# A change to a kernel

A Trainium2 kernel in Tile. Each change is traced through the code before it is run; then its result is given, and at the end why.

## The inputs

From the reference program:

~~~python
D_MODEL = 1024
BATCH = 1
SEQ = 128
DEPTH = 2
DEC_BATCH = 1
DEC_SEQ = 256
PAST_LEN = 128
GRID_W = 64
HEAD_DIM = 64
D_MIX = D_MODEL
GROUP_W = D_MIX // 4
H_A = GROUP_W // HEAD_DIM
H_B = GROUP_W // HEAD_DIM
KV_B = H_B // 2
H_C = GROUP_W // HEAD_DIM
KV_C = H_C // 2
D_HY = GROUP_W
HY_ORDER = 2
HY_IN = (HY_ORDER + 1) * D_HY
SHORT_CONV = 3
FILTER_EMB = 33
FILTER_FW = 64
HY_FAST_DECAY = 0.3
HY_SLOW_DECAY = 1.5
HY_TARGET = 0.01
D_FF = 256 * ((8 * D_MODEL // 3 + 255) // 256)
N_MOD = 9
MLSTM_CHUNK = 64
Q_BLOCK = 128
WINDOW = 128
ROPE_BASE = 10000.0
EPS = 1e-6
IN_SIZES = (GROUP_W, GROUP_W, GROUP_W, GROUP_W, 2 * H_A, 2 * H_A,
            GROUP_W, KV_B * HEAD_DIM, KV_B * HEAD_DIM,
            GROUP_W, KV_C * HEAD_DIM, KV_C * HEAD_DIM,
            HY_IN)
N_IN = sum(IN_SIZES)
F32 = jnp.float32
kernel_name = 'hybrid_diffusion_trunk_step'
_first_inputs = setup_inputs
_narrow_inputs = setup_inputs
~~~

The reference program's inputs, by name, type and shape:

~~~text
x_prompt: float32 [1, 128, 1024]
x_sample: float32 [1, 256, 1024]
state_mlstm_C: float32 [1, 2, 2, 4, 64, 64]
state_mlstm_n: float32 [1, 2, 2, 4, 64]
state_mlstm_m: float32 [1, 2, 2, 4]
cache_gattn_k: float32 [1, 2, 128, 2, 64]
cache_gattn_v: float32 [1, 2, 128, 2, 64]
cache_swa_k: float32 [1, 2, 128, 2, 64]
cache_swa_v: float32 [1, 2, 128, 2, 64]
c: float32 [1, 1024]
c_ctx: float32 [1024]
w_ada: float32 [2, 1024, 9216]
b_ada: float32 [2, 9216]
g_ff1: float32 [2, 1024]
w1_gate: float32 [2, 1024, 2816]
w1_up: float32 [2, 1024, 2816]
w1_down: float32 [2, 2816, 1024]
g_mix: float32 [2, 1024]
w_in: float32 [2, 1024, 2832]
b_gates: float32 [2, 16]
g_mlstm: float32 [2, 256]
g_qnorm: float32 [2, 64]
g_knorm: float32 [2, 64]
sinks: float32 [2, 4]
conv_w: float32 [2, 3, 768]
conv_b: float32 [2, 768]
filt_w1: float32 [2, 33, 64]
filt_b1: float32 [2, 64]
filt_w2: float32 [2, 64, 64]
filt_b2: float32 [2, 64]
filt_w3: float32 [2, 64, 256]
filt_b3: float32 [2, 256]
filt_freq: float32 [2, 64]
hyena_bias: float32 [2, 256]
w_out: float32 [2, 1024, 1024]
g_ff2: float32 [2, 1024]
w2_gate: float32 [2, 1024, 2816]
w2_up: float32 [2, 1024, 2816]
w2_down: float32 [2, 2816, 1024]
g_final: float32 [1024]
~~~

## The kernel

This version passes the check below. Parts that the changes do not touch are left out, as marked.

~~~python
import math
from contextlib import ExitStack
import numpy as np
import concourse.bass as bass
import concourse.tile as tile
from concourse import mybir
from concourse._compat import with_exitstack
F32 = mybir.dt.float32
F32R = mybir.dt.float32r
BF16 = mybir.dt.bfloat16
I32 = mybir.dt.int32
AF = mybir.ActivationFunctionType
ALU = mybir.AluOpType
AX = mybir.AxisListType
P = 128
DM = 1024
KD = DM // P
NP_, NS = 128, 256
NT = NP_ + NS
DEPTH = 2
# ... lines 21 to 23 left out
HD = 64
EPS = 1e-6
NEG = -1.0e30
CW = 256
KC = 4
WCH = KC * CW
# ... lines 30 to 32 left out
C_AQ, C_AK, C_AV, C_AO, C_AI, C_BQ, C_BK, C_CQ, C_CK, C_DU = 0, 256, 512, 768, 1024, 1040, 1296, 1552, 1808, 2064
# ... lines 34 to 83 left out
def trunk_kernel(ctx: ExitStack, tc: tile.TileContext, I: dict, C: dict, O: list):
    nc = tc.nc
    V, S, G, T = nc.vector, nc.scalar, nc.gpsimd, nc.tensor
    const = ctx.enter_context(tc.tile_pool(name="const", bufs=1))
    xp = ctx.enter_context(tc.tile_pool(name="xp", bufs=1))
    wst = ctx.enter_context(tc.tile_pool(name="wst", bufs=4))
    whi = ctx.enter_context(tc.tile_pool(name="whi", bufs=4))
    wlo = ctx.enter_context(tc.tile_pool(name="wlo", bufs=4))
# ... lines 92 to 96 left out
    def mm(name):
        return pmm.tile([P, 512], F32, tag="mm", name=name)
    def small(name):
        return psm.tile([P, 512], F32, tag="sm", name=name)
    def bc(ap, shape):
        return ap.to_broadcast(shape)
# ... lines 103 to 126 left out
    def col(name, i=0, n=1):
        g, r = rows[name]
        return ctile[g][:, r + i:r + i + n]
# ... lines 130 to 135 left out
    ident = cload("ident", [P, P], C["ident"], eng=nc.scalar)
# ... lines 137 to 155 left out
    def residual_in(acc, sqs):
        cols_c()
        S.activation(out=sc[:, :, 0], in_=col("c_ctx", 0, 8), func=AF.Silu)
        S.activation(out=sc[:, :, 1], in_=col("c", 0, 8), func=AF.Silu)
        for b in range(3):
            tb = slice(b * P, (b + 1) * P)
# ... lines 162 to 177 left out
        V.tensor_scalar(out=yi, in0=ai, scalar1=1, scalar2=None, op0=ALU.logical_shift_right)
        V.tensor_scalar(out=yi, in0=yi, scalar1=-1.0, scalar2=float(0x5F3759DF), op0=ALU.mult, op1=ALU.add)
        for _ in range(3):
# ... lines 181 to 184 left out
    def weights(src, nk, ncol, name, paired=False):
        return weights_split(weights_load(src, nk, ncol, name, paired), nk, ncol, name)
    def weights_load(src, nk, ncol, name, paired=False):
        n = nk * ncol
        st = wst.tile([P, WCH], F32, tag="wst", name="st_" + name)
        out = st[:, :n].rearrange("p (k f) -> p k f", k=nk)
        if paired:
            for kv in range(2):
                nc.sync.dma_start(out=out[kv * 64:kv * 64 + 64], in_=src.rearrange("(kv g d) f -> kv d g f", kv=2, g=2)[kv])
        else:
            nc.sync.dma_start(out=out, in_=src.rearrange("(k p) f -> p k f", p=P))
        return st
    split_ins = []
    def weights_split(st, nk, ncol, name):
        n = nk * ncol
        hi = whi.tile([P, WCH], F32R, tag="whi", name="hi_" + name)
        lo = wlo.tile([P, WCH], F32R, tag="wlo", name="lo_" + name)
# ... lines 202 to 204 left out
    def prod3(out, lh, ll, rh, rl, start, stop):
        T.matmul(out, lhsT=lh, rhs=rh, start=start, stop=False)
        T.matmul(out, lhsT=lh, rhs=rl, start=False, stop=False)
        T.matmul(out, lhsT=ll, rhs=rh, start=False, stop=stop)
    def split(src, hi, lo):
        S.copy(hi, src)
        V.tensor_tensor(out=lo, in0=src, in1=hi.bitcast(F32), op=ALU.subtract)
# ... lines 212 to 219 left out
        V.tensor_tensor(out=mp, in0=sums.rearrange("p (k s) -> p k s", s=2), in1=bc(badd[:, l, kt:kt + n].unsqueeze(2), [P, n, 2]), op=ALU.add)
        V.tensor_tensor(out=mp, in0=mp, in1=bc(bmul[:, l, kt:kt + n].unsqueeze(2), [P, n, 2]), op=ALU.mult)
# ... lines 222 to 230 left out
    def ada_reduce_now(acc, l, kt, n):
        pm = sm.tile([P, 6], F32, tag="adasum", bufs=2, name="adasum")
        for s in range(2):
            pt = small(f"ada{l}_{kt}")
# ... lines 235 to 239 left out
    def ada_reduce(acc, l, kt, n):
# ... lines 241 to 249 left out
        pt = small(f"ada{l}_{kt}")
# ... lines 251 to 267 left out
    def stager(pair):
        turn = [0]
# ... lines 270 to 275 left out
    class Filler:
        late = []
        def __init__(self, units, stage):
            self.units, self.stage, self.run, self.credit = list(units), stage, [], 0.0
# ... lines 280 to 309 left out
    class Norm:
        def __init__(self, name, l=0, sh=0, scl=0, early=True, pair=0):
            self.name, self.l, self.sh, self.scl, self.early, self.pair = name, l, sh, scl, early, pair
            self.acc = sm.tile([P, NT], F32, tag="sqacc", bufs=1, name="acc" + name)
# ... lines 314 to 333 left out
        def rms_sum(self):
            st = small("st" + self.name)
            for b in range(3):
                tb = slice(b * P, (b + 1) * P)
# ... lines 338 to 362 left out
        def apply_k(self, k):
            t = sm.tile([P, NT], F32, tag="nt", bufs=3, name="nt")
            for s, (t0, n) in enumerate(STREAMS):
                tb, shift = slice(t0, t0 + n), mcol(self.l, self.sh, s, k)
# ... lines 367 to 377 left out
        for s, (t0, n) in enumerate(STREAMS):
# ... lines 379 to 386 left out
    def ffn(l, wg, wu, wd, gate, name, nm, nxt, units, mid=None, last=None, pre=None):
        with pre["pools"] if pre else ExitStack() as pools:
            ht = pre["ht"] if pre else pools.enter_context(tc.tile_pool(name="ht" + name, bufs=2, reuse_waits="tile"))
            ah, al = [], []
            def hid_tiles(i, f0, f1):
                hid = pools.enter_context(tc.tile_pool(name=f"hid{i}{name}", bufs=1, reuse_waits="tile"))
                for f in range(f0, f1):
                    for q, ts in (("h", ah), ("l", al)):
                        ts.append(hid.tile([P, NT], F32R, name=f"a{q}{f}"))
# ... lines 396 to 399 left out
            rd = 8.0 * len(units[1]) / 24 * 1.03
# ... lines 401 to 415 left out
            for j in range(KF // 2):
                early = j == 0
                first = early and pre
# ... lines 419 to 561 left out
        V.tensor_tensor(out=s1, in0=sA, in1=sB, op=ALU.add)
# ... lines 563 to 565 left out
        V.tensor_scalar(out=arg, in0=a1, scalar1=frc, scalar2=None, op0=ALU.mult)
# ... lines 567 to 579 left out
        V.tensor_scalar(out=s2, in0=ps2[:, :NT], scalar1=col("filt_b2"), scalar2=None, op0=ALU.add)
        V.tensor_scalar(out=arg2, in0=s2, scalar1=fr, scalar2=None, op0=ALU.mult)
# ... lines 582 to 604 left out
    def mixer_constants():
        K = {}
        wmask32 = sm.tile([P, 2 * P], F32, tag="nt", bufs=3, name="wmask32")
        nc.gpsimd.dma_start(out=wmask32, in_=C["wmask"])
        K["wmask"] = const.tile([P, 2 * P], BF16, name="wmask")
        tc.keep_in_program_order(S.copy(K["wmask"], wmask32))
        K["ident16"] = const.tile([P, P], BF16, name="ident16")
        tc.keep_in_program_order(S.copy(K["ident16"], ident))
        for nm_, ap, shape in (("gq", I["g_qnorm"], [P, DEPTH, HD]), ("gk", I["g_knorm"], [P, DEPTH, HD]),
                               ("sinks", I["sinks"], [P, DEPTH, 4])):
            K[nm_] = const.tile(shape, F32, name=nm_)
            nc.gpsimd.dma_start(out=K[nm_], in_=ap.partition_broadcast(P))
        tc.keep_in_program_order(V.tensor_scalar(out=K["gq"], in0=K["gq"], scalar1=0.125, scalar2=None, op0=ALU.mult))
        for nm_ in ("bi", "bf", "m0r"):
            K[nm_] = const.tile([GR, DEPTH], F32, name=nm_)
# ... lines 620 to 625 left out
    GR = GB + 4
    def mixer(l, K, nm, nxt, fill):
        win_l = I["w_in"][l]
        mxs = ExitStack()
        mx = mxs.enter_context(tc.tile_pool(name=f"mx{l}", bufs=1, reuse_waits="tile"))
        am = mxs.enter_context(tc.tile_pool(name=f"at{l}", bufs=1, reuse_waits="tile"))
        mes = ExitStack()
        ml = mes.enter_context(tc.tile_pool(name=f"ml{l}", bufs=1, reuse_waits="tile"))
# ... lines 634 to 638 left out
        def tok_major(ps, c0, name):
            for kc in range(0, KD, 2):
# ... lines 641 to 643 left out
                for b in range(3):
                    tb = slice(b * P, (b + 1) * P)
# ... lines 646 to 666 left out
        for i, c0 in enumerate((C_AQ, C_AK)):
# ... lines 668 to 681 left out
        hh, hl = nm.hh, nm.hl
        ch, cl = (wide(2 * nm.pair + i)[:, :, :NT] for i in range(2))
# ... lines 684 to 695 left out
        G.tensor_copy(out=gpad.rearrange("p (k g f) -> p k g f", k=KD, g=4)[:, :, :, 0:4], in_=gw.rearrange("p k (g f) -> p k g f", g=4))
        gwh, gwl = weights_split(gpad, KD, P, f"gates{l}")
        pg = small("gates")
        for k in range(KD):
            prod3(pg[:, :NT], gwh[:, k, :], gwl[:, k, :], hh[k], hl[k], k == 0, k == KD - 1)
# ... lines 701 to 703 left out
        fg, la, Br, ar, Mr = (grow(t) for t in ("E", "E", "nb", "ga", "nb"))
        S.copy(fg, pg[64:64 + GR, :NT])
        V.tensor_scalar(out=fg, in0=fg, scalar1=K["bf"][:, l:l + 1], scalar2=None, op0=ALU.add)
        V.scalar_tensor_tensor(out=la, in0=fg, scalar=-1.0, in1=fg, op0=ALU.mult, op1=ALU.min)
        S.activation(out=la, in_=la, func=AF.Exp)
        S.activation(out=la, in_=la, func=AF.Ln, bias=1.0)
        V.scalar_tensor_tensor(out=fg, in0=fg, scalar=0.0, in1=la, op0=ALU.min, op1=ALU.subtract)
        def scan(o, i, inits, **ops):
            for r in (slice(0, GB), slice(GB, GR)):
                for (t0, n), init in zip(STREAMS, inits):
                    f = lambda t: t[r, t0:t0 + n] if r.start == 0 else t[r, t0:t0 + n][:, ::-1]
                    one = lambda: bc(ones[r, 0:1], [r.stop - r.start, n])
                    V.tensor_tensor_scan(out=f(o), data0=f(i) if o is Mr else one(), data1=f(i), initial=init if isinstance(init, float) else init[r], **ops)
        scan(Br, fg, (0.0, 0.0), op0=ALU.mult, op1=ALU.add)
        V.scalar_tensor_tensor(out=ar, in0=pg[0:GR, :NT], scalar=K["bi"][:, l:l + 1], in1=Br, op0=ALU.add, op1=ALU.subtract)
        scan(Mr, ar, (0.0, K["m0r"][:, l:l + 1]), op0=ALU.max, op1=ALU.max)
# ... lines 720 to 722 left out
        mt, wr = grow("E"), grow("E")
        V.tensor_tensor(out=mt, in0=Mr, in1=Br, op=ALU.add)
# ... lines 725 to 727 left out
        S.activation(out=em, in_=mt, func=AF.Exp, scale=-1.0)
        S.activation(out=wr, in_=Mr, func=AF.Exp, scale=-1.0, bias=K["m0r"][:, l:l + 1])
        pr = small("prow")
        for i, t in enumerate((ar, em, wr)):
            for b in range(3):
                T.transpose(pr[:, (3 * i + b) * GR:(3 * i + b + 1) * GR], t[:, b * P:(b + 1) * P], ident[:GR, :GR])
        gt = mx.tile([P, 3, 3, 8], F32, name="gt")
        prv = pr[:, 0:9 * GR].rearrange("p (i b g) -> p i b g", i=3, b=3)
        for d in range(2):
            for i in range(3):
                S.copy(gt[:, i, :, d * 4:d * 4 + 4], prv[:, i, :, d * GB:d * GB + 4])
        at, emt, wi = gt[:, 0], gt[:, 1], gt[:, 2, 1:3]
        pvo = [mm(f"pvo{b}") for b in range(3)]
# ... lines 741 to 743 left out
        G.memset(va[:, :, :, HD:HD + 1], 1.0)
        for b in range(3):
            S.copy(va[:, b, :, 0:HD], pvo[b][:, 0:256].rearrange("p (h d) -> p h d", h=4))
        for b in range(3):
            S.activation(out=so[:, b, :], in_=pvo[b][:, 256:512], func=AF.Sigmoid)
        V.tensor_tensor(out=so, in0=so, in1=bc(gsml.unsqueeze(1), [P, 3, 256]), op=ALU.mult)
        Cn = ml.tile([P, 2, 2, 2, HD + 1], F32, name="Cn")
        G.memset(Cn, 0.0)
        for d in range(2):
            for par in range(2):
                r = slice(par * 64, par * 64 + 64)
                nc.gpsimd.dma_start(out=Cn[r, :, d, par, 0:HD], in_=I["state_mlstm_C"][0, l, d].rearrange("(hh par) d e -> par d hh e", par=2)[par])
                nc.gpsimd.dma_start(out=Cn[r, :, d, par, HD:HD + 1],
                                    in_=I["state_mlstm_n"][0, l, d].rearrange("(hh par) (d o) -> par d hh o", par=2, o=1)[par],
                                    allow_slow_non_contiguous=True)
        scP = ml.tile([P, 4, P], F32, name="scP")
        for par in range(2):
            pP = small("pP")
            r = slice(par * 64, par * 64 + 64)
            for c in range(2):
                T.matmul(pP[:, c * P:(c + 1) * P], lhsT=qk[r, 2 + c, 0:NP_], rhs=qk[r, c, 0:NP_], start=True, stop=True)
            S.copy(scP[:, par::2, :], pP[:, 0:256].rearrange("p (h t) -> p h t", h=2))
        kS = ml.tile([P, 4, HD], F32, tag="kS", name="kS")
        pk = small("pk")
        for m in range(2):
            T.transpose(pk[:, m * P:(m + 1) * P], qk[:, 2 + m, 0:NP_], ident)
        S.copy(kS, pk[:, 0:256].rearrange("p (h d) -> p h d", h=4))
        kw = ml.tile([P, 2, 4, HD], F32, name="kw")
        hs = ml.tile([P, 3, 256], F32, name="hs")
        inter = [sm.tile([P, 2, 3 * P], F32, tag="adacc", bufs=2, name="inter").rearrange("p a c -> p (a c)")[:, :8 * (HD + 1)]
                 .rearrange("p (d h e) -> p d h e", d=2, h=4) for _ in range(2)]
        for b in range(2):
            for c in range(2):
                pI = small("pI")
                T.matmul(pI[:, :4 * (HD + 1)], lhsT=qk[:, c, (b + 1) * P:(b + 2) * P], rhs=Cn[:, c].rearrange("p d h e -> p (d h e)"), start=True, stop=True)
                V.tensor_tensor(out=inter[b][:, :, 2 * c:2 * c + 2, :], in0=pI[:, :4 * (HD + 1)].rearrange("p (d h e) -> p d h e", d=2, h=2),
                                in1=bc(wi[:, b, :].rearrange("p (d h) -> p d h", d=2)[:, :, 2 * c:2 * c + 2].unsqueeze(3), [P, 2, 2, HD + 1]), op=ALU.mult)
        pSs = {}
        for h in range(4):
            c = h // 2
            if h % 2 == 0:
                for hh_ in (h, h + 1):
                    pSs[hh_] = small("pS")
                for s in range(2):
                    for hh_ in (h, h + 1):
                        r = slice((hh_ % 2) * 64, (hh_ % 2) * 64 + 64)
# ... lines 790 to 793 left out
            for d in range(2):
# ... lines 795 to 797 left out
                E = ml.tile([P, 512], F32, tag="E", bufs=2, name="E")
# ... lines 799 to 801 left out
                def diff(o, i, bias, mask):
                    V.scalar_tensor_tensor(out=o, in0=i, scalar=bias, in1=mask, op0=ALU.subtract, op1=ALU.add)
                two = lambda ap: ap.rearrange("p (b t) -> p b t", b=2)
                diff(E[:, 0:128], nb[:, 0:NP_], a(0), md)
                if d == 0:
                    diff(two(E[:, 128:384]), tsw, a(1), two(cmask[:, 0:256]))
                    diff(E[:, 384:512], nb[:, 256:384], a(2), md)
                else:
                    diff(E[:, 128:256], nb[:, 128:256], a(1), md)
                    diff(two(E[:, 256:512]), tsw, a(2), two(cmask[:, 256:512]))
                S.activation(out=E, in_=E, func=AF.Exp, scale=-1.0)
                V.tensor_scalar(out=kw[:, d, h, :], in0=kS[:, h, :], scalar1=E[:, 127:128] if d == 0 else E[:, 0:1], scalar2=None, op0=ALU.mult)
                V.tensor_tensor(out=E[:, 0:128], in0=scP[:, h, :], in1=E[:, 0:128], op=ALU.mult)
                V.tensor_tensor(out=E[:, 128:512], in0=pS[:, d * 128:d * 128 + 384], in1=E[:, 128:512], op=ALU.mult)
                po = small("poq")
                terms = (((0, 0),), ((1, 256),), ((1, 128), (2, 384))) if d == 0 else (((0, 0),), ((1, 128), (2, 384)), ((2, 256),))
                for b in range(3):
                    for i, (sb, off) in enumerate(terms[b]):
                        T.matmul(po[:, b * 65:(b + 1) * 65], lhsT=E[:, off:off + P], rhs=va[:, sb, h, :], start=(i == 0), stop=(i == len(terms[b]) - 1))
                num = ml.tile([P, 3, HD + 1], F32, tag="num", bufs=2, name="num")
                S.copy(num[:, 0, :], po[:, 0:65])
                for b in range(1, 3):
                    V.tensor_tensor(out=num[:, b, :], in0=po[:, b * 65:(b + 1) * 65], in1=inter[b - 1][:, d, h, :], op=ALU.add)
                den = ml.tile([P, 3], F32, tag="den", bufs=2, name="den")
                V.tensor_tensor(out=den, in0=num[:, :, HD], in1=emt[:, :, g], op=ALU.max)
                V.scalar_tensor_tensor(out=den, in0=num[:, :, HD], scalar=-1.0, in1=den, op0=ALU.mult, op1=ALU.max)
                V.reciprocal(out=den, in_=den)
                hv = hs[:, :, h * HD:(h + 1) * HD]
                if d == 0:
                    V.tensor_tensor(out=hv, in0=num[:, :, 0:HD], in1=bc(den.unsqueeze(2), [P, 3, HD]), op=ALU.mult)
                else:
                    V.tensor_tensor(out=num[:, :, 0:HD], in0=num[:, :, 0:HD], in1=bc(den.unsqueeze(2), [P, 3, HD]), op=ALU.mult)
                    V.tensor_tensor(out=hv, in0=hv, in1=num[:, :, 0:HD], op=ALU.add)
        rh = head_rstd(lambda b: hs[:, b, :], 4, "mh")
        V.tensor_tensor(out=so, in0=so, in1=hs, op=ALU.mult)
        V.tensor_tensor(out=hs.rearrange("p b (h d) -> p (b h) d", h=4), in0=so.rearrange("p b (h d) -> p (b h) d", h=4),
                        in1=bc(rh.rearrange("p b h -> p (b h)").unsqueeze(2), [P, 12, HD]), op=ALU.mult)
        to_cat(hs, 0)
        for d in range(2):
            pc = small("pc")
            for h in range(4):
                T.matmul(pc[:HD, h * 65:(h + 1) * 65], lhsT=kw[:, d, h, :], rhs=va[:, 0, h, :], start=True, stop=True)
            cs = ml.tile([HD, 4, HD + 1], F32, tag="cs" if d == 0 else "kS", name="cs")
            S.copy(cs, pc[:HD, 0:260].rearrange("p (h e) -> p h e", h=4))
            nc.scalar.dma_start(out=O[2][0, l, d].rearrange("h d e -> d h e"), in_=cs[:, :, 0:HD])
            nc.scalar.dma_start(out=O[3][0, l, d].rearrange("h (d o) -> d h o", o=1), in_=cs[:, :, HD:HD + 1], allow_slow_non_contiguous=True)
        QW = 2 * NT
        PAIRS = [(b, g) for b in (1, 2, 0) for g in range(2)]
        class Group:
            def __init__(self, grp):
                self.isB = isB = grp == "B"
                pa = [mm(f"pa{b}") for b in range(3)]
                tok_major(pa, C_BQ if isB else C_CQ, f"{grp}{l}")
                self.kc = am.tile([P, 2 * HD], F32, tag="kc" + grp, name="kc")
                self.vc = am.tile([P, 2, HD], F32, tag="vc" + grp, name="vc")
                ksrc, vsrc = (I["cache_gattn_k"], I["cache_gattn_v"]) if isB else (I["cache_swa_k"], I["cache_swa_v"])
                nc.gpsimd.dma_start(out=self.kc, in_=ksrc[0, l].rearrange("t h d -> t (h d)"))
                nc.gpsimd.dma_start(out=self.vc, in_=vsrc[0, l])
                raw = [am.tile([P, 384], F32, tag="raw", bufs=3, name="raw") for b in range(3)]
                self.vt = vt = am.tile([P, 3, 2, HD], F32, tag="vt" + grp, name="vt")
                for b in range(3):
                    S.copy(raw[b], pa[b][:, 0:384])
                    S.copy(vt[:, b], pa[b][:, 384:512].rearrange("p (h d) -> p h d", h=2))
                ko, vo = (5, 6) if isB else (7, 8)
                nc.scalar.dma_start(out=O[vo][0, l], in_=vt[:, 0])
                self.qT = am.tile([P, QW + 4 * P], F32, tag="qT" + grp, name="qT")
                rr = head_rstd(lambda b: raw[b], 6, "qn") if isB else None
                self.blocks = {}
                for b in (1, 2, 0):
                    hat = am.tile([P, 6, HD], F32, tag="hat", bufs=3, name="hat")
                    qv = hat[:, 0:4, :].rearrange("p (g kv) d -> p kv g d", g=2)
                    rq = raw[b][:, 0:256].rearrange("p (kv g d) -> p kv g d", kv=2, g=2)
                    rk = raw[b][:, 256:384].rearrange("p (h d) -> p h d", h=2)
                    kh = hat[:, 4:6, :]
                    if b == 0:
                        kh = am.tile([P, 2, HD], F32, tag="ko", name="ko") if isB else rk
                    if isB:
                        rn = raw[b].rearrange("p (h d) -> p h d", h=6)
                        V.tensor_tensor(out=rn, in0=rn, in1=bc(rr[:, b, :].unsqueeze(2), [P, 6, HD]), op=ALU.mult)
                        V.tensor_tensor(out=qv, in0=rq, in1=bc(K["gq"][:, l:l + 1, :].unsqueeze(1), [P, 2, 2, HD]), op=ALU.mult)
                        V.tensor_tensor(out=kh, in0=rk, in1=bc(K["gk"][:, l:l + 1, :], [P, 2, HD]), op=ALU.mult)
                    else:
                        S.mul(qv, rq, 0.125)
                        if b:
                            S.copy(kh, rk)
                    if b == 0:
                        nc.gpsimd.dma_start(out=O[ko][0, l], in_=kh)
                    else:
                        cosb = rope[:, b - 1, 0:1, :]
                        sinb = rope[:, b - 1, 1, :].rearrange("p (a h f) -> p a h f", a=2, h=2)
# ... lines 892 to 901 stand in the diff
                for j, src in enumerate(self.blocks[b]):
                    T.transpose(p[:, j * P:(j + 1) * P], src.rearrange("p h d -> p (h d)"), ident)
                S.copy(self.qT[:, :3 * NT].rearrange("p (j t) -> p j t", j=3)[:, :, b * P:(b + 1) * P], p[:, :NT].rearrange("p (j t) -> p j t", j=3))
            def cached(self):
# ... lines 906 to 960 stand in the diff
        hy = hes.enter_context(tc.tile_pool(name=f"hy{l}", bufs=1, reuse_waits="tile"))
        dftf = load_dft(hy)
        dfti128 = cload("dfti128", [96, 256], C["dfti128"], hy)
        dfti256 = hy.tile([P, 2, 512], F32, name="dfti256")
        nc.gpsimd.dma_start(out=dfti256[:, 0, :], in_=C["dfti256"][0:P, :])
# ... lines 966 to 1007 stand in the diff
            for si, L, blks, nft in HPARTS:
# ... lines 1009 to 1014 stand in the diff
                    pb = hy.tile([P, 2, P], F32, tag="hb", name="hb")
                    V.tensor_tensor(out=pa[:fn], in0=X, in1=H[:fn], op=ALU.mult)
                    V.tensor_tensor(out=pb[:fn], in0=X, in1=H[:fn, ::-1, :], op=ALU.mult)
                    Y = hy.tile([P, 2, P], F32, tag=f"Y{si}_{f0}", name="Y")
                    V.tensor_tensor(out=Y[:fn, 0, :], in0=pa[:fn, 0, :], in1=pa[:fn, 1, :], op=ALU.subtract)
                    V.tensor_tensor(out=Y[:fn, 1, :], in0=pb[:fn, 0, :], in1=pb[:fn, 1, :], op=ALU.add)
                    yt[si, f0] = Y
                    yield
            py = bank("py")
            for si, L, t0, parts in ((0, 128, 0, ((0, 96, dfti128),)), (1, 256, 128, ((0, 128, dfti256[:, 0, :]), (128, 64, dfti256[:, 1, :])))):
                seq = [(f0, fn, D, ri) for f0, fn, D in parts for ri in range(2)]
# ... lines 1026 to 1078 stand in the diff
                p = [mm(f"pwo{m}") for m in range(4)]
                for i, k0 in enumerate((0, 2, 4, 6)):
                    w_src = I["w_out"][l][k0 * P:(k0 + 2) * P, q * 512:(q + 1) * 512]
                    w = weights(w_src, 2, 512, f"wo{l}{q}{k0}", paired=k0 in (2, 4))
                    for m in range(4):
                        for k in range(2):
                            prod3(p[m][:, :NT], w[0][:, k, m * P:(m + 1) * P], w[1][:, k, m * P:(m + 1) * P], ch[:, k0 + k, :], cl[:, k0 + k, :],
                                  i == 0 and k == 0, i == 3 and k == 1)
                        if i < 3:
                            next(last, None)
                for m in range(4):
                    resid(4 * q + m, p[m], l, 5)
                    nxt.prep(4 * q + m)
        hes.close()
        mxs.close()
    def units(l, k0, k1):
        return [(l, k, min(3, k1 - k)) for k in range(k0, k1, 3)]
    n0 = Norm("a0", 0, 0, 1)
    p0 = {"g": [mm(f"pg{m}") for m in range(2)], "u": [mm(f"pu{m}") for m in range(2)]}
    p0["pools"] = ExitStack()
    p0["ht"] = p0["pools"].enter_context(tc.tile_pool(name="hta0", bufs=2, reuse_waits="tile"))
    p0["shift"] = sm.tile([P, 2, 2, 2], F32, tag="shift", bufs=1, name="shift")
    K = {}
    def start(sp):
        w0, wa = {}, {}
        def load_ada(part, cc):
            wa[part, cc] = sp.tile([P, KD, CW], F32, tag="w", name="wst0")
            ada_load(wa[part, cc], 0, part * KD + 2 * cc, 2)
        rows_ = {}
        def ada_pe(part, cc):
            for _ in ada_pe_halves(part, cc):
                pass
        def ada_pe_halves(part, cc):
            pr = small("adar")
            for k in range(KD):
                if k == KD // 2:
                    yield
                T.matmul(pr[:2, :CW], lhsT=sc[:, k, :], rhs=wa[part, cc][:, k, :], start=(k == 0), stop=(k == KD - 1))
            rows_[part, cc] = sp.tile([2, CW], F32, tag="adarow", bufs=2, name="adarow")
            S.copy(rows_[part, cc], pr[:2, :CW])
            yield
        def ada_pe_finish(part, cc):
            pm = small("adat")
            for m in range(2):
                T.transpose(pm[:, 2 * m:2 * m + 2], rows_[part, cc][:, m * P:(m + 1) * P], ident[:2, :2])
            ada_finish(0, part * KD + 2 * cc, 2, pm[:, :4])
        def gained(k0, k1):
            for k in range(k0, k1):
                n0.gained(k)
        def applied(cc):
            ks = (2 * cc, 2 * cc + 1)
            ts = [sm.tile([P, NT], F32, tag="nt", bufs=3, name="nt") for _ in ks]
            for k, t in zip(ks, ts):
                for s, (t0, n) in enumerate(STREAMS):
                    tb = slice(t0, t0 + n)
                    V.scalar_tensor_tensor(out=t[:, tb], in0=x[k][:, tb], scalar=mcol(0, n0.scl, s, k), in1=n0.r[:, tb], op0=ALU.mult, op1=ALU.mult)
            for k, t in zip(ks, ts):
                for s, (t0, n) in enumerate(STREAMS):
                    S.activation(out=n0.hh[k][:, t0:t0 + n], in_=t[:, t0:t0 + n], func=AF.Identity, bias=mcol(0, n0.sh, s, k))
            for k, t in zip(ks, ts):
                for s, (t0, n) in enumerate(STREAMS):
                    tb = slice(t0, t0 + n)
                    V.scalar_tensor_tensor(out=n0.hl[k][:, tb], in0=t[:, tb], scalar=mcol(0, n0.sh, s, k), in1=n0.hh[k][:, tb].bitcast(F32), op0=ALU.add, op1=ALU.subtract)
        def join(m):
            p0.setdefault("sums", {})[m] = early_sums(p0["ht"], p0, m, n0.r)
        def products(cc, half=None):
            for k in (2 * cc, 2 * cc + 1) if half is None else (2 * cc + half,):
                for m in range(2):
                    for q in "gu":
                        w = w0[q, k // KC]
                        prod3(p0[q][m][:, :NT], w[0][:, k % KC, m * P:(m + 1) * P], w[1][:, k % KC, m * P:(m + 1) * P],
                              n0.xh[:, k, :NT], n0.xl[:, k, :NT], k == 0, k == KD - 1)
        def load_w(kc):
            for q in "gu":
                w0[q, kc] = weights_load(I["w1_gate" if q == "g" else "w1_up"][0][kc * KC * P:(kc + 1) * KC * P, 0:CW], KC, CW, f"pre{q}{kc}")
        def load_next():
            return {q: weights_load(I["w1_gate" if q == "g" else "w1_up"][0][0:KC * P, CW:2 * CW], KC, CW, f"pre1{q}") for q in "gu"}
        def split_next(st):
            p0["ahead"] = {(1, 0): {q: weights_split(st[q], KC, CW, f"pre1{q}") for q in "gu"}}
        def split_w(kc):
            for q in "gu":
                w0[q, kc] = weights_split(w0[q, kc], KC, CW, f"pre{q}{kc}")
        def ada_dve(part, cc):
            acc = ada_acc()
            for k in range(KD):
                ada_product(acc, wa[part, cc], 2, k)
                yield
            ada_reduce_now(acc, 0, part * KD + 2 * cc, 2)
            yield
        def shift_rows():
            sh = sp.tile([P, KD, 34], F32, tag="sh", bufs=1, name="sh")
            shr = sp.tile([P, KD, 34], F32R, tag="shr", bufs=1, name="shr")
            G.memset(sh, 0.0)
            fold = sp.tile([34, 2], F32, tag="fold", bufs=1, name="fold")
            G.memset(fold, 0.0)
            S.copy(fold[0:2, :], ident[0:2, 0:2])
            S.copy(fold[32:34, :], ident[32:34, 32:34])
            yield
            pr = small("shrow")
            b = mod[:, 0, 0:KD, :]
            S.copy(shr[:, :, 0:2], b)
            V.tensor_tensor(out=sh[:, :, 32:34], in0=b, in1=shr[:, :, 0:2].bitcast(F32), op=ALU.subtract)
            S.copy(shr[:, :, 2:34], sh[:, :, 2:34])
            for kc in range(0, KD, KC):
                for i, q in enumerate("gu"):
                    for k in range(kc, kc + KC):
                        w = w0[q, k // KC]
                        for n, h in ((34, 0), (2, 1)) if k < KD - 1 else ((2, 1), (34, 0)):
                            T.matmul(pr[:n, i * CW:(i + 1) * CW], lhsT=shr[:, k, 0:n], rhs=w[h][:, k % KC, :], start=(i == 0 and k == 0 and h == 0), stop=(i == 1 and k == KD - 1 and h == 0))
                if kc == 0:
                    yield
            row = sp.tile([34, 2 * CW], F32, tag="shrow", bufs=1, name="shrow")
            S.copy(row, pr[:34, :])
            pm = small("shcol")
            for i in range(4):
                T.matmul(pm[:, 2 * i:2 * i + 2], lhsT=row[:, i * P:(i + 1) * P], rhs=fold, start=True, stop=True)
            S.copy(p0["shift"], pm[:, 0:8].rearrange("p (q m s) -> p q m s", q=2, m=2))
            yield
# ... lines 1197 to 1209 left out
        next(shift)
        def steps(g, n):
            for _ in range(n):
                next(g)
# ... lines 1214 to 1216 left out
        next(a11)
        ada_pe_finish(1, 0)
        st = n0.rms_sum()
        gained(0, 2)
        next(a11)
        r = n0.rms_root(st)
# ... lines 1223 to 1227 left out
        products(0)
        ada_pe_finish(1, 2)
        steps(a00, 1)
        gained(4, 6)
        ada_pe(1, 3)
        steps(a00, 1)
        ada_pe_finish(1, 3)
        products(1)
        steps(a00, 1)
        gained(6, 7)
        steps(a00, 1)
        gained(7, 8)
        steps(a00, 4)
        ada_pe(0, 2)
        steps(a01, 2)
        next(a00)
        ada_pe_finish(0, 2)
        products(2)
        steps(a01, 2)
        n0.rbcast(r)
        steps(a01, 4)
        ada_pe(0, 3)
        next(a01)
        ada_pe_finish(0, 3)
        products(3, 0)
        next(shift)
        products(3, 1)
        applied(0)
        split_next(next_w)
        next(shift)
# ... lines 1258 to 1262 left out
    cols_m = columns("m", [("conv_w", I["conv_w"].rearrange("l j (k p) -> (l j k) p", p=P), 36, nc.gpsimd),
                           ("conv_b", row128(I["conv_b"]), 12, nc.gpsimd), ("hy_b", row128(I["hyena_bias"]), 4, nc.gpsimd),
                           ("g_mix", row128(I["g_mix"]), 16, nc.gpsimd), ("g_ff2", row128(I["g_ff2"]), 16, nc.gpsimd)])
    with tc.tile_pool(name="start", bufs=6, reuse_waits="tile") as sp, tc.manual_schedule():
# ... lines 1267 to 1269 left out
    next(filters)
    def between(j, half):
# ... lines 1272 to 1295 left out
    for l in range(DEPTH):
        nx = Norm(f"m{l}", l, 3, 4, pair=nm.pair)
        ffn(l, I["w1_gate"], I["w1_up"], I["w1_down"], 2, f"a{l}", nm, nx, plan["a", l], between if l == 0 else None, pre=p0 if l == 0 else None)
        nm, nx = nx, Norm(f"b{l}", l, 6, 7, pair=1 - nx.pair)
        mixer(l, K, nm, nx, Filler(plan["m", l], small_stage))
        nm = nx
        nx = Norm("a1", 1, 0, 1, pair=nm.pair) if l == 0 else Norm("fin", early=False, pair=nm.pair)
# ... lines 1303 to 1324 left out
def kernel(**inputs):
# ... lines 1326 to 1337 left out
    for i, shape in enumerate(_OUTS):
        outs.append(nc.dram_tensor(f"out_{i}_dram", shape, F32, kind="ExternalOutput").ap())
# ... lines 1340 to 1343 left out
~~~

## The check

Each version is built for the chip and then run in the instruction-level simulator with its race detector on. The run must end, and the outputs must be finite and agree with the reference within bounds. A version can fail by a data race, a semaphore race, a deadlock, NaN or inf, wrong values, a read of memory that it has not written, or a refusal by the build. The simulator fills memory that was never written with NaN and refuses most reads of bytes that still belong to an earlier tile. Tile gives a tile its slot at its first write; tiles of one tag take their slots in the order in which the code first writes them, while other ready work may be reordered; a deadlock over slots is found when the kernel is built.

## Change 1, to the kernel above

~~~diff
--- before.py
+++ after.py
@@ -892,10 +892,11 @@
                         t = am.tile([P, 6, HD], F32, tag="rt", bufs=2, name="rt")
                         hv = hat.rearrange("p n (a h f) -> p n a h f", a=2, h=2)
                         tv = t.rearrange("p n (a h f) -> p n a h f", a=2, h=2)
+                        E = V if isB else G
                         for hf in range(2):
-                            V.tensor_tensor(out=tv[:, :, :, hf, :], in0=hv[:, :, :, 1 - hf, :], in1=bc(sinb[:, :, hf, :].unsqueeze(1), [P, 6, 2, 16]), op=ALU.mult)
-                        V.tensor_tensor(out=hat, in0=hat, in1=bc(cosb, [P, 6, HD]), op=ALU.mult)
-                        V.tensor_tensor(out=hat, in0=hat, in1=t, op=ALU.add)
+                            E.tensor_tensor(out=tv[:, :, :, hf, :], in0=hv[:, :, :, 1 - hf, :], in1=bc(sinb[:, :, hf, :].unsqueeze(1), [P, 6, 2, 16]), op=ALU.mult)
+                        E.tensor_tensor(out=hat, in0=hat, in1=bc(cosb, [P, 6, HD]), op=ALU.mult)
+                        E.tensor_tensor(out=hat, in0=hat, in1=t, op=ALU.add)
                     self.blocks[b] = [hat[:, 0:2, :], hat[:, 2:4, :], kh]
             def queries(self, b):
                 p = mm("pqT")
@@ -906,55 +907,63 @@
                 p = mm("pkc")
                 T.transpose(p[:, :P], self.kc, ident)
                 S.copy(self.qT[:, QW + 3 * P:], p[:, :P])
-            def scores(self, b, g):
-                isB, qT = self.isB, self.qT
-                n = P if b == 0 else 3 * P
+        class Pair:
+            def __init__(self, gr, b, g):
+                self.gr, self.b, self.g = gr, b, g
+                self.n = P if b == 0 else 3 * P
+                self.sink = 0 if gr.isB else 1
+            def scores(self):
+                gr, b, g, n = self.gr, self.b, self.g, self.n
+                isB, qT = gr.isB, gr.qT
                 k0 = QW if b == 0 else QW + P
-                ss = [small("s") for _ in range(2)]
+                self.ss = [small("s") for _ in range(2)]
+                for kv, s in enumerate(self.ss):
+                    r = slice(kv * 64, kv * 64 + 64)
+                    T.matmul(s[:, 0:n], lhsT=qT[r, g * NT + b * P:g * NT + (b + 1) * P], rhs=qT[r, k0:k0 + n], start=True, stop=isB or b == 0)
+                if not isB:
+                    far = P if b == 1 else 0
+                    for s in self.ss if b else ():
+                        T.matmul(s[:, far:far + P], lhsT=K["ident16"], rhs=K["wmask"][:, (b - 1) * P:b * P], start=False, stop=True)
+                    for kv, s in enumerate(self.ss):
+                        T.matmul(s[:, n:n + 1], lhsT=ident, rhs=K["sinks"][:, l, 2 * kv + g:2 * kv + g + 1], start=True, stop=True)
+            def maxima(self):
+                n = self.n + self.sink
+                self.st = am.tile([P, 4], F32, tag="ast", bufs=4, name="ast")
+                for kv, s in enumerate(self.ss):
+                    V.tensor_reduce(out=self.st[:, kv:kv + 1], in_=s[:, :n], axis=AX.X, op=ALU.max, negate=True)
+            def exps(self):
+                n = self.n + self.sink
+                self.pe = [am.tile([P, NT + 1], F32, tag="pe", bufs=2, name="pe") for _ in range(2)]
+                for kv, s in enumerate(self.ss):
+                    S.activation(out=self.pe[kv][:, :n], in_=s[:, :n], func=AF.Exp, bias=self.st[:, kv:kv + 1], accum_out=self.st[:, 2 + kv:3 + kv])
+            def recip(self):
+                V.reciprocal(out=self.st[:, 2:4], in_=self.st[:, 2:4])
+            def turn(self):
                 for kv in range(2):
-                    r = slice(kv * 64, kv * 64 + 64)
-                    T.matmul(ss[kv][:, 0:n], lhsT=qT[r, g * NT + b * P:g * NT + (b + 1) * P], rhs=qT[r, k0:k0 + n], start=True, stop=isB or b == 0)
-                if not isB:
-                    for kv in range(2):
-                        if b:
-                            far = P if b == 1 else 0
-                            T.matmul(ss[kv][:, far:far + P], lhsT=K["ident16"], rhs=K["wmask"][:, (b - 1) * P:b * P], start=False, stop=True)
-                    for kv in range(2):
-                        T.matmul(ss[kv][:, n:n + 1], lhsT=ident, rhs=K["sinks"][:, l, 2 * kv + g:2 * kv + g + 1], start=True, stop=True)
-                    n += 1
-                pes = []
-                for kv, s in enumerate(ss):
-                    st = am.tile([P, 2], F32, tag="ast", bufs=4, name="ast")
-                    nmx, den = st[:, 0:1], st[:, 1:2]
-                    V.tensor_reduce(out=nmx, in_=s[:, :n], axis=AX.X, op=ALU.max, negate=True)
-                    pe = am.tile([P, NT + 1], F32, tag="pe", bufs=2, name="pe")
-                    S.activation(out=pe[:, :n], in_=s[:, :n], func=AF.Exp, bias=nmx, accum_out=den)
-                    V.reciprocal(out=den, in_=den)
-                    n_ = P if b == 0 else 3 * P
-                    S.activation(out=pe[:, :n_], in_=pe[:, :n_], func=AF.Identity, scale=den)
-                    pes.append(pe)
-                return ss, pes
-            def turned(self, b, ss, pes):
-                pts = []
-                n = P if b == 0 else 3 * P
+                    for j in range(self.n // P):
+                        T.transpose(self.ss[kv][:, j * P:(j + 1) * P], self.pe[kv][:, j * P:(j + 1) * P], ident)
+            def copies(self):
+                n = self.n
+                self.pt = [am.tile([P, NT], F32, tag="pts", bufs=2, name="pts") for _ in range(2)]
+                V.tensor_copy(out=self.pt[0][:, :n], in_=self.ss[0][:, :n])
+                S.copy(self.pt[1][:, :n], self.ss[1][:, :n])
+            def values(self):
+                gr = self.gr
+                vs = (gr.vt[:, 0],) if self.b == 0 else (gr.vt[:, 1], gr.vt[:, 2], gr.vc)
                 for kv in range(2):
-                    for j in range(n // P):
-                        T.transpose(ss[kv][:, j * P:(j + 1) * P], pes[kv][:, j * P:(j + 1) * P], ident)
-                    t = am.tile([P, NT], F32, tag="pts", bufs=2, name="pts")
-                    if kv:
-                        S.copy(t[:, :n], ss[kv][:, :n])
-                    else:
-                        V.tensor_copy(out=t[:, :n], in_=ss[kv][:, :n])
-                    pts.append(t)
-                return pts
-            def valued(self, b, g, ss, pts):
-                vs = (self.vt[:, 0],) if b == 0 else (self.vt[:, 1], self.vt[:, 2], self.vc)
-                o = ss[0][:, NT:NT + P]
+                    T.matmul(self.ss[1][kv * 64:kv * 64 + 64, NT:NT + P], lhsT=bc(self.st[:, 2 + kv:3 + kv], [P, HD]), rhs=ident, start=True, stop=True)
                 for j, v in enumerate(vs):
                     for kv in range(2):
-                        T.matmul(o[kv * 64:kv * 64 + 64, :], lhsT=v[:, kv, :], rhs=pts[kv][:, j * P:(j + 1) * P], start=(j == 0), stop=(j == len(vs) - 1))
-                k = (2 if self.isB else 4) + g
-                split(o, ch[:, k, b * P:(b + 1) * P], cl[:, k, b * P:(b + 1) * P])
+                        T.matmul(self.ss[0][kv * 64:kv * 64 + 64, NT:NT + P], lhsT=v[:, kv, :], rhs=self.pt[kv][:, j * P:(j + 1) * P],
+                                 start=(j == 0), stop=(j == len(vs) - 1))
+            def divided(self):
+                self.rd = am.tile([P, P], F32, tag="rd", bufs=2, name="rd")
+                self.t = am.tile([P, P], F32, tag="ot", bufs=2, name="ot")
+                S.copy(self.rd, self.ss[1][:, NT:NT + P])
+                V.tensor_tensor(out=self.t, in0=self.ss[0][:, NT:NT + P], in1=self.rd, op=ALU.mult)
+            def out(self):
+                k, tb = (2 if self.gr.isB else 4) + self.g, slice(self.b * P, (self.b + 1) * P)
+                split(self.t, ch[:, k, tb], cl[:, k, tb])
         groups = [Group("B"), Group("C")]
         mes.close()
         hes = ExitStack()
@@ -966,42 +975,42 @@
         nc.gpsimd.dma_start(out=dfti256[0:64, 1, :], in_=C["dfti256"][P:192, :])
         UW = NT + 3
         SEGS = ((0, NP_, 1), (NP_, NS, 130))
-        def hyena_in(m, uc):
-            for g in (1, 2, 0):
-                c0 = C_DU + g * 256 + m * P
-                w = weights(win_l[:, c0:c0 + P], KD, P, f"du{l}{m}{g}")
-                p = mm(f"pdu{g}")
-                for k in range(KD):
-                    prod3(p[:, :NT], w[0][:, k, :], w[1][:, k, :], hh[k], hl[k], k == 0, k == KD - 1)
-                    if k < KD - 1:
-                        yield
-                t6 = 2 * g + m
-                u = hy.tile([P, UW], F32, tag="hu", bufs=2, name="hu")
-                for c in (0, 129, 386):
-                    G.memset(u[:, c:c + 1], 0.0)
-                for t0, n, o0 in SEGS:
-                    S.copy(u[:, o0:o0 + n], p[:, t0:t0 + n])
-                o = hy.tile([P, UW], F32, tag=f"uc{g}", bufs=1 if g == 2 else 2, name=f"uc{g}")
-                n = UW - 2
-                cw = lambda j: col("conv_w", (l * 3 + j) * 6 + t6)
+        hus = [hy.tile([P, UW], F32, name=f"hu{i}") for i in range(2)]
+        for u in hus:
+            for c in (0, 129, 386):
+                G.memset(u[:, c:c + 1], 0.0)
+        INPUTS = [(m, g) for m in range(2) for g in (1, 2, 0)]
+        ucs = [{}, {}]
+        def convolved(i, p):
+            m, g = INPUTS[i]
+            t6 = 2 * g + m
+            u = hus[i % 2]
+            o = hy.tile([P, UW], F32, tag=f"uc{g}", bufs=1 if g == 2 else 2, name=f"uc{g}")
+            n = UW - 2
+            cw = lambda j: col("conv_w", (l * 3 + j) * 6 + t6)
+            def first():
+                for t0, n_, o0 in SEGS:
+                    S.copy(u[:, o0:o0 + n_], p[:, t0:t0 + n_])
                 S.activation(out=o[:, 1:1 + n], in_=u[:, 1:1 + n], func=AF.Identity, scale=cw(1), bias=col("conv_b", l * 6 + t6))
+            def second():
                 V.scalar_tensor_tensor(out=o[:, 1:1 + n], in0=u[:, 0:n], scalar=cw(0), in1=o[:, 1:1 + n], op0=ALU.mult, op1=ALU.add)
                 V.scalar_tensor_tensor(out=o[:, 1:1 + n], in0=u[:, 2:2 + n], scalar=cw(2), in1=o[:, 1:1 + n], op0=ALU.mult, op1=ALU.add)
-                uc[g] = o
+                ucs[m][g] = o
                 if g == 2:
-                    V.tensor_tensor(out=uc[1][:, 1:386], in0=uc[1][:, 1:386], in1=uc[2][:, 1:386], op=ALU.mult)
-                yield
+                    V.tensor_tensor(out=ucs[m][1][:, 1:386], in0=ucs[m][1][:, 1:386], in1=o[:, 1:386], op=ALU.mult)
+            return first, second
         def hyena(m, uc, bank):
             Hs = {}
             for key in ((0, 0), (1, 0), (1, 128)):
                 hd = Hd[l, key[0], key[1]]
-                Hs[key] = hy.tile([P, 2, P], F32, tag=f"Hs{key[0]}_{key[1]}", name="Hs")
+                Hs[key] = hy.tile([P, 2, P], F32, tag=f"Hs{key[0]}_{key[1]}", bufs=2, name="Hs")
                 nc.gpsimd.dma_start(out=Hs[key][:hd.shape[0]], in_=hd.rearrange("p (r c) -> p r c", r=2)[:, :, m * P:(m + 1) * P])
             z = uc[1]
             zt = hy.tile([P, 3, P], F32, tag="zt", name="zt")
             pz = bank("pz")
             for b, t0 in enumerate((1, 130, 258)):
                 T.transpose(pz[:, b * P:(b + 1) * P], z[:, t0:t0 + P], ident)
+            yield
             S.copy(zt, pz[:, :NT].rearrange("p (b c) -> p b c", b=3))
             yield
             yt = {}
@@ -1009,6 +1018,7 @@
                 for f0, fn in nft:
                     pX = bank("pX")
                     forward_dft(pX, dftf, L, f0, fn, zt, blks, P)
+                    yield
                     H = Hs[si, f0]
                     X = pX[:fn, 0:256].rearrange("p (r c) -> p r c", r=2)
                     pa = hy.tile([P, 2, P], F32, tag="ha", name="ha")
@@ -1026,53 +1036,116 @@
                 for i, (f0, fn, D, ri) in enumerate(seq):
                     T.matmul(py[:, t0:t0 + L], lhsT=yt[si, f0][:fn, ri, :], rhs=D[:fn, ri * L:(ri + 1) * L],
                              start=(i == 0), stop=(i == len(seq) - 1))
+            yield
             yd = hy.tile([P, NT], F32, tag="hut", name="yd")
             for t0, n, o0 in SEGS:
                 V.scalar_tensor_tensor(out=yd[:, t0:t0 + n], in0=z[:, o0:o0 + n], scalar=col("hy_b", l * 2 + m), in1=py[:, t0:t0 + n], op0=ALU.mult, op1=ALU.add)
                 V.tensor_tensor(out=yd[:, t0:t0 + n], in0=yd[:, t0:t0 + n], in1=uc[0][:, o0:o0 + n], op=ALU.mult)
             split(yd, ch[:, 6 + m, :], cl[:, 6 + m, :])
             yield
-        ucs = [{}, {}]
-        def filling():
-            yield from hyena_in(0, ucs[0])
-            first = hyena(0, ucs[0], mm)
-            for i, _ in enumerate(hyena_in(1, ucs[1])):
-                if i % 4 == 3:
-                    next(first, None)
+        aux, wdu = [], {}
+        def du_load(i):
+            if i < len(INPUTS):
+                m, g = INPUTS[i]
+                c0 = C_DU + g * 256 + m * P
+                wdu[i] = weights_load(win_l[:, c0:c0 + P], KD, P, f"du{l}{m}{g}")
+        def du_split(i):
+            n = KD * P
+            hi = whi.tile([P, WCH], F32R, tag="whi", name=f"hi_du{l}{i}")
+            lo = wlo.tile([P, WCH], F32R, tag="wlo", name=f"lo_du{l}{i}")
+            st = wdu[i]
+            def first():
+                S.copy(hi[:, :n], st[:, :n])
+            def second():
+                V.tensor_tensor(out=lo[:, :n], in0=st[:, :n], in1=hi[:, :n].bitcast(F32), op=ALU.subtract)
+                wdu[i] = tuple(w[:, :n].rearrange("p (k f) -> p k f", k=KD) for w in (hi, lo))
+            return first, second
+        second = []
+        def take():
+            if aux:
+                first, then = aux.pop(0)
+                first()
+                second.append(then)
+        def finished():
+            while second:
+                second.pop(0)()
+        def products():
+            for i in range(len(INPUTS)):
+                while not isinstance(wdu[i], tuple):
+                    take()
+                    finished()
+                du_load(i + 2)
+                if i + 1 < len(INPUTS):
+                    aux.append(du_split(i + 1))
+                p = mm("pdu")
+                for k in range(KD):
+                    prod3(p[:, :NT], wdu[i][0][:, k, :], wdu[i][1][:, k, :], hh[k], hl[k], k == 0, k == KD - 1)
+                    if k < KD - 1:
+                        yield
+                aux.append(convolved(i, p))
                 yield
-            for _ in first:
-                yield
-        between = filling()
-        def products(n):
+        inputs_ = products()
+        def some(n):
             for _ in range(n):
-                next(between, None)
+                next(inputs_, None)
+        pairs = [Pair(gr, b, g) for gr in groups for b, g in PAIRS]
+        ready = set()
+        def queried(i):
+            if i < len(pairs):
+                gr, b = pairs[i].gr, pairs[i].b
+                if (gr, b) not in ready:
+                    ready.add((gr, b))
+                    if b == 1:
+                        gr.cached()
+                    gr.queries(b)
+        du_load(0)
+        du_load(1)
+        first_half = None
+        with tc.manual_schedule(engines={nc.tensor.engine, nc.scalar.engine, nc.vector.engine}):
+            aux.append(du_split(0))
+            some(4)
+            queried(0)
+            some(2)
+            pairs[0].scores()
+            pairs[0].maxima()
+            pairs[0].exps()
+            some(2)
+            queried(2)
+            pairs[0].recip()
+            for i, pr in enumerate(pairs):
+                nx = pairs[i + 1] if i + 1 < len(pairs) else None
+                pr.turn()
+                pr.copies()
+                if nx:
+                    nx.scores()
+                if first_half is None and len(ucs[0]) == 3:
+                    first_half = hyena(0, ucs[0], mm)
+                if first_half:
+                    next(first_half, None)
+                take()
+                some(2 if pr.b else 1)
+                pr.values()
+                if nx:
+                    nx.maxima()
+                    nx.exps()
+                pr.divided()
+                if first_half:
+                    next(first_half, None)
+                finished()
+                pr.out()
+                if nx:
+                    nx.recip()
+                queried(i + 4)
+                some(2 if pr.b else 1)
+            for _ in inputs_:
+                pass
+            while aux:
+                take()
+                finished()
+        if first_half is None:
+            first_half = hyena(0, ucs[0], mm)
         with tc.manual_schedule(engines={nc.tensor.engine}):
-            steps = [(gr, b, g) for gr in groups for b, g in PAIRS]
-            ready = set()
-            def inputs(i):
-                if i < len(steps):
-                    gr, b, g = steps[i]
-                    if (gr, b) not in ready:
-                        ready.add((gr, b))
-                        if b == 1:
-                            gr.cached()
-                        gr.queries(b)
-            products(4)
-            inputs(0)
-            products(2)
-            inputs(2)
-            live = {0: groups[0].scores(*PAIRS[0])}
-            products(2)
-            for i, (gr, b, g) in enumerate(steps):
-                if i + 1 < len(steps):
-                    live[i + 1] = steps[i + 1][0].scores(*steps[i + 1][1:])
-                ss, pes = live.pop(i)
-                pts = gr.turned(b, ss, pes)
-                products(2 if b else 1)
-                gr.valued(b, g, ss, pts)
-                inputs(i + 4)
-                products(2 if b else 1)
-            for _ in between:
+            for _ in first_half:
                 pass
             last = hyena(1, ucs[1], small)
             for q in range(2):
~~~

### Trace

1. Hunks in order.
- Hunk 1: `E = V if isB else G` moves group C's three rope operations on `hat` and `rt` to GpSimd.
- Hunk 2: `scores/turned/valued` become class `Pair`. `ast` grows to [P,4], tags `rd` and `ot` are new, and the division moves after the value product, through columns `NT:NT+P` of `ss[1]`.
- Hunk 3: `hyena_in` becomes `convolved`, with two fixed `hu` tiles; `Hs` gets `bufs=2`.
- Hunks 4 and 5: `hyena` gains yields after the `pz` transposes, each `forward_dft` and the `py` products.
- Hunk 5 also: weight loads and splits become `du_load`/`du_split` through `aux` and `second`, and TensorE, ScalarE and VectorE run under one `manual_schedule`.

2. Is GpSimd legal in the rope lines? The operands are `tv`, `hv`, `sinb`, `cosb`, `hat` and `t`. `hat` and `t` come from `am`, and `rope` is indexed like an SBUF tile, its allocation not printed. The Trainium skill's GPSIMD page bars PSUM, and `rk`, `rq` come from `raw`, an SBUF copy of `pa`. For C, `qv` and `kh` are filled by `S.mul(qv, rq, 0.125)` and `S.copy(kh, rk)` before the rope. `E` is local to `__init__`, so the mLSTM tile of that name is untouched. Consecutive Pool instructions stay partition-aligned, and Tile places the waits. Closed.

3. Pair algebra. In `values`, lhsT is `bc(self.st[:, 2 + kv:3 + kv], [P, HD])` and rhs is `ident`. Output[m, q] = sum over p of st[p]·ident[p, q] = 1/den[q], the same for all 64 rows m. For kv=0 it fills rows 0–63, for kv=1 rows 64–127, matching the value rows `kv * 64:kv * 64 + 64`. The multiplication by `rd` therefore equals the old scaling of `pe`. For C, `exps` runs over n+1 columns, so the denominator still contains the sink, while `turn` uses `self.n // P` = 3 or 1 blocks and omits it.

4. PSUM columns and written bits. The sink sits at column n: 384 or 128. Columns 384–511 of `ss[1]` are overwritten by `values`, after `exps` read column 384 and `copies` read 0–383. In `ss[0]` the kv=0 and kv=1 groups lie in different quadrants, so one `start=(j == 0)` does not clear the other's bits. In `scores`, each mask product (`start=False`) follows its own `start=True` in the same bank, and the sink product comes last, as its `start=True` clears bits nobody adds to later. At b=0 there is no mask and `stop` is true. Sound.

5. Read operands. `divided` copies `ss[1]` to `rd` first, so VectorE reads one PSUM tensor, `ss[0]`, plus SBUF `rd`. `recip` for pair 0 precedes the loop, and `nx.recip()` precedes the next `values`. `st[:, 0:2]` comes from `maxima`, `st[:, 2:4]` from `accum_out`. All are written before their first read.

6. Slots of the pair tiles. `nx.exps()` takes both `pe` slots after `pr.turn()` read the old ones. `copies` of pair i+1 takes both `pts` after `values` of pair i. Four `sm` tiles live at `nx.scores()`, as many as the removed loop held through `live[i + 1]`. The previous pair's last reader, `divided`, stands before the next `scores`. No backward wait there.

7. Generator by hand. Each input takes eight `next` calls. Before the loop 4+2+2=8 finish input 0: `aux` = [split1, conv0]. Pair 0: `take` runs split1's copy; `some(2)` finds `wdu[1]` not a tuple, takes conv0, then `finished` runs both seconds. Could the `while` spin? Split i+1 is queued when input i starts, so `aux` still holds it or `second` does. Pair 1 finishes input 1; pair 2 takes conv1; pair 3 finishes input 2; pair 4 takes conv2, making `len(ucs[0]) == 3`. Pair 5 opens `first_half`. The loop supplies 2·(4·4+2·2)=40 calls, total 48=6·8. conv5 drains in the final `while aux`.

8. `mm` slots. Four must exist, since `pwo` holds four. Worst moments: current `pdu`, an untaken conv's `pdu`, one of `pX`/`pz`/`py`. At pair 7, `pX` is written, conv3 is taken, then input 4 writes `p`; `queries` tiles are evacuated immediately. At most three or four are live, and each evacuator comes earlier in code than a fifth first write. No deadlock here.

9. Convolution memory. `hus` columns 0, 129 and 386 are zeroed once; the copies write 1–128 and 130–385 only, so the zeros last. Reads span 0–386. `o` is written at 1–385 and the hyena reads 1–128 and 130–385. `uc2` with one buffer is finished in conv1 before conv4 reuses it. Closed.

10. Yield count for `last`. The new `hyena` has 2+6+1+1=10 yields. The output loop steps it at i<3 over four m: 12 calls in q=0 before i=3 reads `ch[:, 6 + k]`. Ten fit within twelve, so channel 7 is written first. `first_half` gets up to 14 calls, then a full drain.

11. Does holding ScalarE in order close a cycle over `hat`? `hat` has three slots; B takes all three. C's `S.mul(qv, ...)`, coded before the block, needs a slot freed by B's `queries` inside it. Those transposes follow `some(4)`, which needs ScalarE's `hi` copy inside the block. If the block's ScalarE work had to follow all earlier ScalarE work, that is a cycle. If order binds only the block's own instructions, C's multiplication enters once B's transposes are done: B b=1 before the loop, C b=1 wanted at pair 2. The printed lines show no barrier at entry, and the definition of `manual_schedule` is not printed. This stays the open risk.

12. Space. `rd` and `ot` add 2 KiB, `Hs` 3 KiB; other pools are not fully printed, so no total forms. Weight slots: in code order two `wst` tiles at most, two `whi`/`wlo` pairs, of four.

13. Weighing: algebra, written bits, slots and generator counts all hold. The riskiest new access is the reciprocal broadcast into `ss[1]` columns 384–511, closed by `copies` and `exps` having read the bank earlier in code. The leftover doubts are the `hat` slots under ScalarE order (a deadlock at build) and 5 KiB of space. The forecast is a pass.

Verdict before the run: it passes the check (chance of passing: 70 in 100).

### Result

The version read memory that it had not written, or went out of bounds.

~~~text
RuntimeError: Attempt to read data for sbuf tensor qT_4478 (id: 599) accessed memory that's potentially conflicting with
  - al3_711 (line 395, id: 109)
  - ah4_712 (line 395, id: 110)
~~~

## Trying a fix

The message says that a read of `qT_4478` met bytes still counted to `al3_711` and `ah4_712`, the `hid` tiles of `ffn`: those columns of `qT` had no write yet. Pair 0 is b=1, g=0 of group B. `scores` then reads keys from `k0 = QW + P` = 896 for 384 columns, 896–1279. `queried(0)` runs `cached()`, which writes 1152–1279, and `queries(1)`, which writes key columns 896–1023. Columns 1024–1151 are block 2's keys, written by `queries(2)`. The change put `queried(2)` after `pairs[0].scores()`; the removed loop had `inputs(2)` before it. The repair must write block 2 before the first scores. Group C is served: `queried(6)` and `queried(8)` run at pairs 2 and 4, its first scores at pair 5.

~~~diff
--- before.py
+++ after.py
@@ -1107,9 +1107,9 @@
             queried(0)
             some(2)
+            queried(2)
             pairs[0].scores()
             pairs[0].maxima()
             pairs[0].exps()
             some(2)
-            queried(2)
             pairs[0].recip()
             for i, pr in enumerate(pairs):
~~~

With `queried(2)` ahead of `pairs[0].scores()`, columns 896–1279 of `qT` are all written before the read, and Tile makes the product wait for the copies. Four `mm` tiles suffice: the first `pdu`, `pkc` and two `pqT`, the last three evacuated at once. The generator calls keep their number and order, and B's second `hat` is freed earlier. The build had already placed the slots; what remains is a later fault hidden by this stop. Chance of passing: 85 in 100.

The patched version passed the check.

The passing run confirms that writing block 2's keys before pair 0's scores removes the fault; the patched version was not run on a chip. It is a cure, because the missing producer now precedes its reader. It gives up one placement: `queried(2)` no longer stands between `pairs[0].exps()` and `pairs[0].recip()`, where only `some(2)` remains.

## Why change 1 failed

Tile derives its dependencies from program order, so a write coded after a read is held behind that read and cannot feed it. Before the change, `inputs(0)` and `inputs(2)` both stood ahead of `groups[0].scores(*PAIRS[0])`. A chip would be harmed too (not run): by the code, pair 0 would score its queries against leftover bytes, which the message counts to `hid` tiles, in one third of its keys, giving wrong attention for that pair.

The trace in hindsight. Step 5 went wrong in its scope; what it says of the operands it lists holds. Under "Read operands" it closed with "All are written before their first read" after checking only `st`, `rd` and the PSUM operands. Step 4 looked at the matmuls of `scores` for bank bits only. No step asked who writes `rhs=qT[r, k0:k0 + n]` before the read, although the moved `queried(2)` was printed in the change. Step 7 walked through the same opening lines, but counted generator calls only. Setting the three key blocks of the slice against the copy in `queries` and the one in `cached` would have shown the gap.

Step 13 then called the reciprocal broadcast the riskiest new access and left the read of `qT` out of its doubts. Pair 1 was safe, since its scores come inside the loop, after `queried(2)`. Step 1 did not list the moved `queried(2)`; it also put the `yield` after the `pz` transposes in hunks 4 and 5, though hunk 3 adds it, a slip without effect.

Step 11's doubt about `hat` slots was no fault: the patched version keeps those lines, builds and passes. Step 12's doubt about space falls likewise, since the patch changes no tile.

To carry over. When a change moves a producer call relative to a consumer that reads a wide slice of a tile assembled by several calls, list each column block of the slice with the call that writes it, and check that every one stands earlier in the code than the read, also where the first read is placed ahead of the loop.
